# Paged K/V cache loads moved from the SP queue to indirect gathers on the Pool queue, interleaved with the near-mask adds

A Trainium2 kernel in raw Bass, reviewed for correctness before it was run.

## The reference

~~~python
import math
import jax, jax.numpy as jnp
from jax import lax
import numpy as np
D_MODEL = 1024
BATCH = 1
SEQ = 1024
DEPTH = 1
DEC_BATCH = 8
DEC_SEQ = 8
PAST_LEN = 4096
PAGE_SIZE = 128
D_MIX = D_MODEL
D_ATTN = D_MIX // 2
D_CONV = D_MIX - D_ATTN
HEAD_DIM = 64
N_HEADS = D_ATTN // HEAD_DIM
N_IDX_HEADS = 8
IDX_DIM = 32
TOPK_MAX = 256
CONV_WIDTH = 3
D_FF = 4 * D_MODEL
N_BUCKETS = 32
MAX_DISTANCE = 128
Q_BLOCK = 128
EPS = 1e-6
ATTN_SCALE = HEAD_DIM ** -0.5
INDEX_SCALE = (IDX_DIM ** -0.5) * (N_IDX_HEADS ** -0.5)
SPLITS = (D_ATTN, D_ATTN, D_ATTN,
          N_IDX_HEADS * IDX_DIM, IDX_DIM,
          N_IDX_HEADS,
          D_CONV, D_CONV, D_CONV)
D_IN = sum(SPLITS)
kernel_name = "hymba_dsa_shortconv_decode_step"
def rmsnorm(x, g):
    xf = x.astype(jnp.float32)
    y = xf * lax.rsqrt(jnp.mean(xf * xf, axis=-1, keepdims=True) + EPS)
    return (y * g.astype(jnp.float32)).astype(x.dtype)
def t5_bucket(dist):
    n = jnp.maximum(dist, 0)
    max_exact = N_BUCKETS // 2
    nf = jnp.maximum(n, 1).astype(jnp.float32)
    large = max_exact + (jnp.log(nf / max_exact) / math.log(MAX_DISTANCE / max_exact)
                         * (N_BUCKETS - max_exact)).astype(jnp.int32)
    large = jnp.minimum(large, N_BUCKETS - 1)
    return jnp.where(n < max_exact, n, large)
def project(xn, w_in):
    b, t = xn.shape[:2]
    z = xn @ w_in
    q, k, v, qi, ki, wi, bg, cg, h = jnp.split(z, list(np.cumsum(SPLITS)[:-1]), axis=-1)
    q = q.reshape(b, t, N_HEADS, HEAD_DIM)
    k = k.reshape(b, t, N_HEADS, HEAD_DIM)
    v = v.reshape(b, t, N_HEADS, HEAD_DIM)
    qi = qi.reshape(b, t, N_IDX_HEADS, IDX_DIM)
    return q, k, v, qi, ki, wi, bg, cg, h
def indexer_scores(qi, wi, ki):
    s = jnp.einsum('bthd,bsd->bths', qi, ki).astype(jnp.float32)
    return jnp.einsum('bths,bth->bts', jax.nn.relu(s), wi.astype(jnp.float32)) * INDEX_SCALE
def select_keys(scores, q_pos, n_sel):
    k_pos = jnp.arange(scores.shape[-1], dtype=jnp.int32)
    scores = jnp.where(k_pos[None, None, :] <= q_pos[None, :, None], scores, -jnp.inf)
    return lax.top_k(scores, n_sel)[1].astype(jnp.int32)
def gather_rows(src, idx):
    return jax.vmap(lambda s_, i_: s_[i_])(src, idx)
def sparse_attend(q, k_sel, v_sel, q_pos, k_pos, rel_bias):
    logits = jnp.einsum('bthd,btkhd->bhtk', q, k_sel).astype(jnp.float32) * ATTN_SCALE
    dist = q_pos[None, :, None] - k_pos
    bias = rel_bias[t5_bucket(dist)].astype(jnp.float32)
    logits = logits + bias.transpose(0, 3, 1, 2)
    logits = jnp.where((dist >= 0)[:, None], logits, -1e30)
    p = jax.nn.softmax(logits, axis=-1).astype(v_sel.dtype)
    out = jnp.einsum('bhtk,btkhd->bthd', p, v_sel)
    return out.reshape(q.shape[0], q.shape[1], D_ATTN)
def prompt_attention(q, k, v, qi, ki, wi, rel_bias):
    b, s = q.shape[:2]
    n_sel = min(TOPK_MAX, s // 4)
    nb = s // Q_BLOCK
    def block(args):
        qb, qib, wib, pos = args
        idx = select_keys(indexer_scores(qib, wib, ki), pos, n_sel)
        return sparse_attend(qb, gather_rows(k, idx), gather_rows(v, idx), pos, idx, rel_bias)
    to_blocks = lambda a: a.reshape(b, nb, Q_BLOCK, *a.shape[2:]).swapaxes(0, 1)
    pos = jnp.arange(s, dtype=jnp.int32).reshape(nb, Q_BLOCK)
    out = lax.map(block, (to_blocks(q), to_blocks(qi), to_blocks(wi), pos))
    return out.swapaxes(0, 1).reshape(b, s, D_ATTN)
def sample_attention(q, k_new, v_new, qi, ki_new, wi, cache_k, cache_v, cache_kidx,
                     page_table, rel_bias):
    db, t = q.shape[:2]
    past = page_table.shape[1] * PAGE_SIZE
    n_sel = min(TOPK_MAX, (past + t) // 4)
    ki_past = cache_kidx[page_table].reshape(db, past, IDX_DIM)
    ki_all = jnp.concatenate([ki_past, ki_new], axis=1)
    q_pos = past + jnp.arange(t, dtype=jnp.int32)
    idx = select_keys(indexer_scores(qi, wi, ki_all), q_pos, n_sel)
    in_past = idx < past
    pidx = jnp.minimum(idx, past - 1)
    phys = jax.vmap(lambda pt, i: pt[i])(page_table, pidx // PAGE_SIZE)
    off = pidx % PAGE_SIZE
    nidx = jnp.clip(idx - past, 0, t - 1)
    def gather(cache, new):
        return jnp.where(in_past[..., None, None], cache[phys, off], gather_rows(new, nidx))
    return sparse_attend(q, gather(cache_k, k_new), gather(cache_v, v_new), q_pos, idx, rel_bias)
def conv_mixer(bg, cg, h, prev, conv_w):
    u = cg * h
    up = jnp.concatenate([prev.astype(u.dtype), u], axis=1)
    t = u.shape[1]
    y = up[:, 0:t] * conv_w[0]
    for j in range(1, CONV_WIDTH):
        y = y + up[:, j:j + t] * conv_w[j]
    return bg * y, up[:, -(CONV_WIDTH - 1):]
def out_and_mlp(x, a, b, w_out, g_mlp, w_up, w_down):
    x = x + jnp.concatenate([a, b], axis=-1) @ w_out
    hn = rmsnorm(x, g_mlp)
    return x + jnp.square(jax.nn.relu(hn @ w_up)) @ w_down
def setup_inputs(seed: int = 0) -> dict:
    key = jax.random.key(seed)
    ks = jax.random.split(key, 20)
    n_pages = PAST_LEN // PAGE_SIZE
    in_use = DEC_BATCH * n_pages
    n_phys = in_use + max(1, in_use // 4)
    f32 = jnp.float32
    nrm = lambda k, shape, s=1.0: (jax.random.normal(k, shape, f32) * s)
    page_table = jax.random.permutation(ks[0], n_phys)[:in_use].reshape(DEC_BATCH, n_pages).astype(jnp.int32)
    return {
        "x_prompt": nrm(ks[1], (BATCH, SEQ, D_MODEL)),
        "x_sample": nrm(ks[2], (DEC_BATCH, DEC_SEQ, D_MODEL)),
        "cache_k": nrm(ks[3], (DEPTH, n_phys, PAGE_SIZE, N_HEADS, HEAD_DIM)),
        "cache_v": nrm(ks[4], (DEPTH, n_phys, PAGE_SIZE, N_HEADS, HEAD_DIM)),
        "cache_kidx": nrm(ks[5], (DEPTH, n_phys, PAGE_SIZE, IDX_DIM)),
        "state_conv": nrm(ks[6], (DEPTH, DEC_BATCH, CONV_WIDTH - 1, D_CONV)),
        "page_table": page_table,
        "rel_bias": nrm(ks[7], (N_BUCKETS, N_HEADS), 0.5),
        "g_mix": 1.0 + nrm(ks[8], (DEPTH, D_MODEL), 0.01),
        "w_in": nrm(ks[9], (DEPTH, D_MODEL, D_IN), D_MODEL ** -0.5),
        "conv_w": nrm(ks[10], (DEPTH, CONV_WIDTH, D_CONV), CONV_WIDTH ** -0.5),
        "w_out": nrm(ks[11], (DEPTH, D_MIX, D_MODEL), D_MIX ** -0.5),
        "g_mlp": 1.0 + nrm(ks[12], (DEPTH, D_MODEL), 0.01),
        "w_up": nrm(ks[13], (DEPTH, D_MODEL, D_FF), D_MODEL ** -0.5),
        "w_down": nrm(ks[14], (DEPTH, D_FF, D_MODEL), D_FF ** -0.5),
        "g_final": 1.0 + nrm(ks[15], (D_MODEL,), 0.01),
    }
def reference(x_prompt, x_sample, cache_k, cache_v, cache_kidx, state_conv, page_table,
              rel_bias, g_mix, w_in, conv_w, w_out, g_mlp, w_up, w_down, g_final):
    xp, xs = x_prompt, x_sample
    kp_l, vp_l, kip_l, cp_l = [], [], [], []
    ks_l, vs_l, kis_l, cs_l = [], [], [], []
    for l in range(DEPTH):
        q, k, v, qi, ki, wi, bg, cg, h = project(rmsnorm(xp, g_mix[l]), w_in[l])
        a = prompt_attention(q, k, v, qi, ki, wi, rel_bias)
        zeros = jnp.zeros((xp.shape[0], CONV_WIDTH - 1, D_CONV), xp.dtype)
        b, conv_p = conv_mixer(bg, cg, h, zeros, conv_w[l])
        xp = out_and_mlp(xp, a, b, w_out[l], g_mlp[l], w_up[l], w_down[l])
        kp_l.append(k); vp_l.append(v); kip_l.append(ki); cp_l.append(conv_p)
        q, k, v, qi, ki, wi, bg, cg, h = project(rmsnorm(xs, g_mix[l]), w_in[l])
        a = sample_attention(q, k, v, qi, ki, wi, cache_k[l], cache_v[l], cache_kidx[l],
                             page_table, rel_bias)
        b, conv_s = conv_mixer(bg, cg, h, state_conv[l], conv_w[l])
        xs = out_and_mlp(xs, a, b, w_out[l], g_mlp[l], w_up[l], w_down[l])
        ks_l.append(k); vs_l.append(v); kis_l.append(ki); cs_l.append(conv_s)
    y_prompt = rmsnorm(xp, g_final)
    y_sample = rmsnorm(xs, g_final)
    k_prompt = jnp.stack(kp_l); v_prompt = jnp.stack(vp_l)
    kidx_prompt = jnp.stack(kip_l); conv_prompt = jnp.stack(cp_l)
    k_sample = jnp.stack(ks_l); v_sample = jnp.stack(vs_l)
    kidx_sample = jnp.stack(kis_l); conv_sample = jnp.stack(cs_l)
    return (y_prompt, y_sample, k_prompt, v_prompt, kidx_prompt, conv_prompt,
            k_sample, v_sample, kidx_sample, conv_sample)
_drawn_inputs = setup_inputs
def setup_inputs(seed=0):
    import zlib
    import numpy as np
    out = dict(_drawn_inputs(seed))
    spreads = {}
    factors = {}
    for name, (base, spread) in spreads.items():
        noise = np.random.default_rng([zlib.crc32(name.encode()), seed]).standard_normal(out[name].shape)
        drawn = base * np.exp(spread * noise) if base else spread * noise
        out[name] = __import__('jax').numpy.asarray(drawn.astype(out[name].dtype))
    for name, factor in factors.items():
        out[name] = (out[name] * factor).astype(out[name].dtype)
    return out
~~~

## The kernel before

This version passed the check below.

Parts that the change does not touch are left out, as marked.

~~~python
from contextlib import ExitStack
import numpy as np
import concourse.bass as bass
from concourse import mybir
from concourse.alu_op_type import AluOpType as ALU
ACT = mybir.ActivationFunctionType
F32 = mybir.dt.float32
F32R = mybir.dt.float32r
I32 = mybir.dt.int32
BF16 = mybir.dt.bfloat16
U16 = mybir.dt.uint16
U8 = mybir.dt.uint8
AX = mybir.AxisListType.X
ds = bass.ds
P = 128
D = 1024
KT = D // P
SEQ = 1024
NB = SEQ // P
DB, DS = 8, 8
SMP = DB * DS
TOK = SEQ + SMP
PAST, PAGE = 4096, 128
NPG = PAST // PAGE
NPAIR = NPG // 2
H, HD = 8, 64
IH, ID = 8, 32
DA = H * HD
DC = D - DA
FF = 4 * D
TOPK = 256
NBUCK, MAXDIST = 32, 128
EPS = 1e-6
SCALE_Q = HD ** -0.5
SCALE_I = (ID ** -0.5) * (IH ** -0.5)
NEG = -1e30
LOW = -3.4028234663852886e38
TILES = [(t * P, min(P, TOK - t * P)) for t in range((TOK + P - 1) // P)]
NT = len(TILES)
CH = [(0, 384), (384, 384), (768, TOK - 768)]
CW = 384
C_Q, C_K, C_V, C_QI = 0, DA, 2 * DA, 3 * DA
C_KI = C_QI + IH * ID
C_BG = C_KI + ID + IH
C_CG, C_H = C_BG + DC, C_BG + 2 * DC
NIDX = ID + IH
DIN = C_H + DC
FIRST = TOPK // P
SEGW = [(i + 1) * P for i in range(FIRST, NB)]
NEWC = 2 * NPG * P // 4
SEGW.append(NEWC + SMP)
NSEG = len(SEGW)
SEGO = [sum(SEGW[:s]) for s in range(NSEG)]
SMPSEG = NSEG - 1
SCW = sum(SEGW)
TIEBITS = 13
R_GMIX, R_GMLP, R_GFIN, R_CW, R_ST = 0, KT, 2 * KT, 3 * KT, 3 * KT + 3 * (DC // P)
NROWS = R_ST + DB * 2 * (DC // P)
XW, LIMIT = KT * TOK, 52712
SBUF_BASE = 16512
K_ID, K_ONE, K_FREE, K_M01, K_NF, K_CAUS, K_SQ = 0, 128, 256, 384, 448, 512, 768
KW = 784
def build_constants():
# ... lines 64 to 99 left out
            ohs[:, t, i, :] = bucket(dist)[None, :] == np.arange(NBUCK)[:, None]
    col = np.arange(NEWC)
    cpair, ckg, cpg = col // 1024, (col % 1024) // 32, col % 32
    rank = np.zeros((P, NEWC + SMP), np.float32)
    key = (cpg * PAGE + ckg * 4 + cpair * 2)[None, :] + (r // 64)[:, None]
    rank[:, :NEWC] = PAST + DS - key
    rank[:64, NEWC:] = PAST + DS - (PAST + np.arange(SMP) % DS)[None, :]
    sel = np.zeros((P, DB, P), np.float32)
    for b in range(DB):
        sel[r, b, (r // 64) * 64 + b * 8 + r % 8] = 1.0
    ints = np.zeros((P, 64), np.int32)
    ints[:, :31] = 1 << (30 - np.arange(31))
    return {"c_main": c, "c_ohp": ohp, "c_ohs": ohs.reshape(NBUCK, -1), "c_rank": rank.astype(np.uint16),
            "c_sel": sel.reshape(P, -1), "c_seld": seld.reshape(P, -1), "c_bd": own_head.astype(np.uint16), "c_ints": ints,
            "c_tie": np.broadcast_to(2.0 ** (TIEBITS - 1 - np.arange(16, dtype=np.float32)), (P, 16)).copy()}
UNITS = []
for t in range(NT + 1):
    if t < NT:
        UNITS.append(("idx", t, "dve"))
    if t:
        UNITS.append(("kit", t - 1, "dve"))
        if t - 1 >= FIRST:
            UNITS += [("qt", (t - 1, g), "act") for g in range(2)]
UNITS.append(("qd", 0, "dve"))
UNITS += [("v", t, "act") for t in range(NT)]
for t in range(NT):
    UNITS.append(("k", t, "act"))
# ... lines 127 to 134 left out
NFIRST = next(u for u, x in enumerate(UNITS) if x[0] == "v")
UPOS = {(k, x): u for u, (k, x, _) in enumerate(UNITS)}
UCNT = []
# ... lines 138 to 141 left out
NPB = 6
LAST_OF_SLAB = {2: ("k", NT - 1), 3: ("q", (3, 2)), 4: ("bg", (0, 2)), 5: ("bg", (1, 2))}
VLAG = 10
LGN = NB * H
NSTEP = LGN + VLAG + 1
NTILE = DB * NPAIR
STEP_MAX = {H * (b + 1): b for b in range(DB)}
STEP_SUM = {H * (b + 1) + 2: b for b in range(DB)}
STEP_OUT = {H * (b + 1) + VLAG: b for b in range(DB)}
# ... lines 151 to 154 left out
STEP_MASK = {H * (s + FIRST - 1) + 1 + part: (s, part) for s in range(NB - FIRST) for part in range(5)}
STEP_ROW = {H * (i + 1) + 1: i for i in range(NB)}
STEP_TURN = {H * (i + 1) + 2: i for i in range(NB)}
def build(nc, a, outs):
    ctx = ExitStack()
    with ctx:
        def sem(name):
            return ctx.enter_context(nc.semaphore(name))
        def at(name, lo, n, dtype=F32):
            return nc.alloc_sbuf_tensor_at(name, [P, n], dtype, offset=SBUF_BASE + 4 * lo).ap()
        x_region = at("x_region", 0, XW)
# ... lines 166 to 170 left out
        psum = ctx.enter_context(nc.psum_tensor("psum", [P, 8, 512], F32))
        btab = nc.dram_tensor("bias_scratch", [H, P, 383], F32).ap()
        wscr = nc.dram_tensor("wi_scratch", [SMP, IH], F32).ap()
        top = [0]
        def place(n, at=None):
            if at is None:
                at = top[0]
                top[0] += n
            return span(at, at + n), at
        def v3(ap, **k):
            return ap.rearrange("p (a b) -> p a b", **k)
        xT_, XAT = place(KT * TOK)
# ... lines 183 to 226 left out
        V_, VAT = place(NT * DA)
        V = v3(V_, a=NT)
        QIAT = top[0]
# ... lines 230 to 239 left out
        HR = (top[0] + 7) // 8 * 8 - 8 - 2 * CW
# ... lines 241 to 246 left out
        RQ_, _ = place(512, KTAT + 3072)
        RQ = RQ_.rearrange("p (q h r) -> p q h r", q=DS, h=H)
# ... lines 249 to 253 left out
        WB_, _ = place(1024, KTAT + 2048)
        WB = v3(WB_, a=DB)
        SEL_, _ = place(1024, KTAT + 3072)
        SEL = v3(SEL_, a=DB)
# ... lines 258 to 271 left out
        SC, SCAT = place(SCW, XAT)
# ... lines 273 to 276 left out
        RANK = span(QIAT, QIAT + 1056).bitcast(U16)
        TZ = span(QIAT + 1056, QIAT + 2112).bitcast(U16)
        cum = span(NTAT + 8192, NTAT + 8704).bitcast(U16)
        TM = span(QIAT, QIAT + 1056).bitcast(BF16)
        QB_, _ = place(2048, QIAT + 1056)
        QB = QB_.rearrange("p (b a c) -> p b a c", b=DB, a=4)
# ... lines 283 to 295 left out
        LW = NPAIR * P + SMP
        L_, LAT = place(2 * LW, XAT + SEGO[SMPSEG])
        L = v3(L_, a=2)
# ... lines 299 to 315 left out
        HW_ = 4 * CW
        hrelu = v3(at("hrelu", HR, 2 * CW), a=2)
        MB = (KTAT + 7) // 8 * 8
# ... lines 319 to 341 left out
        bs_done, mnear_ready, lg_ready, lg_max = sem("bs_done"), sem("mnear_ready"), sem("lg_ready"), sem("lg_max")
        p_ready, pt_ready, pt_act, pt_dve = sem("p_ready"), sem("pt_ready"), sem("pt_act"), sem("pt_dve")
        pv_done, arow_ready, arow_turned, blk_done = sem("pv_done"), sem("arow_ready"), sem("arow_turned"), sem("blk_done")
        seld_in, pd_ready, pd_done, od_ready = sem("seld_in"), sem("pd_ready"), sem("pd_done"), sem("od_ready")
        rq_ready, mx_ready, kt_used = sem("rq_ready"), sem("mx_ready"), sem("kt_used")
        qb_ready, k_used, v_used, kt_ready = sem("qb_ready"), sem("k_used"), sem("v_used"), sem("kt_ready")
        kt_act, kt_dve, folded, l_done = sem("kt_act"), sem("kt_dve"), sem("folded"), sem("l_done")
        exp_done = sem("exp_done")
        wout_in, x2_turned, x2_dve, x2_act = sem("wout_in"), sem("x2_turned"), sem("x2_dve"), sem("x2_act")
        wup_in, wdn_in, wo_ready, wo_done = sem("wup_in"), sem("wdn_in"), sem("wo_ready"), sem("wo_done")
        up_ready, h_ready, dn_ready, y_done = sem("up_ready"), sem("h_ready"), sem("dn_ready"), sem("y_done")
        wup_hi, wup_lo, wdn_hi, wdn_lo, h_act = sem("wup_hi"), sem("wup_lo"), sem("wdn_hi"), sem("wdn_lo"), sem("h_act")
        pool_turns, qb_zero = sem("pool_turns"), sem("qb_zero")
        y_turned, up_relu, yr_act, yr_dve = sem("y_turned"), sem("up_relu"), sem("yr_act"), sem("yr_dve")
        x_in = [sem(f"x_in{t}") for t in range(NT)]
        x2_in = [sem(f"x2_in{t}") for t in range(NT)]
        slab_in = [sem(f"slab_in{n}") for n in range(8)]
        kring_in = [sem(f"kring_in{s}") for s in range(4)]
        vring_in = [sem(f"vring_in{s}") for s in range(4)]
        kst = [sem("k_stored0"), sem("k_stored1")]
        yst = [sem("y_stored0"), sem("y_stored1")]
        block = ctx.enter_context(nc.Block())
        w_in_v = a["w_in"].rearrange("l (k p) c -> p (l k) c", p=P)
        w_up_v = a["w_up"].rearrange("l (k p) c -> p (l k) c", p=P)
        w_dn_v = a["w_down"].rearrange("l (f p) c -> p (l f) c", p=P)
# ... lines 367 to 370 left out
        ys = outs[1].rearrange("b s d -> (b s) d")
        def rows_of(big, smp, t):
            o, w = TILES[t]
            return big[o:o + w, :] if t < NB else smp
        kp = outs[2].rearrange("l b s h d -> (l b s) (h d)")
        vp = outs[3].rearrange("l b s h d -> (l b s) (h d)")
        kip = outs[4].rearrange("l b s d -> (l b s) d")
        cp = outs[5].rearrange("l b s d -> (l b s) d")
        ks = outs[6].rearrange("l b s h d -> (l b s) (h d)")
        vs = outs[7].rearrange("l b s h d -> (l b s) (h d)")
        kis = outs[8].rearrange("l b s d -> (l b s) d")
        cs = outs[9].rearrange("l b s d -> (l b s) d")
        ck = a["cache_k"].rearrange("l n (r k) h d -> (l n) r (k h d)", k=2)
        cv = a["cache_v"].rearrange("l n (r k) h d -> (l n) r (k h d)", k=2)
        cki = a["cache_kidx"].rearrange("l n r d -> (l n) (r d)")
        NIX = (NB - FIRST + 1) * IH
        ptc, tot = [], 0
        for n in range(LGN):
            ptc.append(tot)
            tot += 1 if n // H < 4 else 2
        pcount = [0]
        for n in range(LGN):
            pcount.append(pcount[-1] + (1 if n // H >= 4 else 0))
        def stat_bank(r, c):
            return c if r == 0 else 6 + c % 2
        GROUP = [(kind, c, j) for kind, c in (("up", 0), ("up", 1), ("down", 0), ("up", 2), ("down", 1), ("down", 2))
                 for j in range(4 if kind == "up" else KT)]
        GCNT = [sum(x[0] == kind for x in GROUP[:u]) for u, (kind, _, _) in enumerate(GROUP)]
        @block.sync
        def _(sp):
# ... lines 401 to 403 left out
            for r0, src in ((R_GMIX, a["g_mix"].rearrange("l (r c) -> (l r) c", c=P)),
# ... lines 405 to 407 left out
                            (R_ST, a["state_conv"].rearrange("l b s (r c) -> (l b s r) c", c=P))):
                sp.dma_start(krow_[r0:r0 + src.shape[0], 0:P], src).then_inc(rows_in, 16)
            for t in range(2, NT):
                sp.dma_start(xrow[t][0:TILES[t][1], :], rows_of(xp, xs, t)).then_inc(x_in[t], 16)
            sp.dma_start(ptb, a["page_table"].rearrange("b g -> (b g)").rearrange("(o n) -> o n", o=1)
                         .broadcast_to([P, DB * NPG])).then_inc(ptab_in, 16)
            sp.dma_start(pgidx, a["page_table"].rearrange("b g -> (b g)").rearrange("(c p) -> p c", p=P), allow_slow_non_contiguous=True).then_inc(pgidx_in, 16)
            sp.dma_start(rbd[0:NBUCK, :], a["rel_bias"]).then_inc(rb_in, 16)
            sp.dma_start(rb31[0:NBUCK, :], a["rel_bias"][NBUCK - 1:NBUCK, :].broadcast_to([NBUCK, H])).then_inc(rb_in, 16)
            sp.dma_start(ohp[0:NBUCK, :], a["c_ohp"]).then_inc(ohp_in, 16)
            sp.dma_start(ohs[0:NBUCK, :], a["c_ohs"]).then_inc(ohs_in, 16)
            sp.dma_start(ints, a["c_ints"]).then_inc(ptab_in, 16)
            sp.dma_start(tieb, a["c_tie"]).then_inc(ptab_in, 16)
            def load_slab(n):
                if n == 0:
                    sp.dma_start(slab[:, 0, :, 0:IH * ID + NIDX], w_in_v[:, :, C_QI:C_QI + IH * ID + NIDX]).then_inc(slab_in[0], 16)
                elif n < 4:
                    c0 = (C_V, C_K, C_Q)[n - 1]
                    sp.dma_start(slab[:, n % 2, :, :], w_in_v[:, :, c0:c0 + 512]).then_inc(slab_in[n], 16)
                else:
                    for g, c0 in enumerate((C_CG, C_H, C_BG)):
                        c0 += (n - 4) * P
                        sp.dma_start(slab[:, n % 2, :, g * P:(g + 1) * P], w_in_v[:, :, c0:c0 + P]).then_inc(slab_in[n], 16)
            load_slab(0)
            load_slab(1)
            sp.wait_ge(bt_sb, 1)
            sp.dma_start(btab, btsb[0:H, :].rearrange("h (o c) -> h o c", o=1).broadcast_to([H, P, 383])).then_inc(bt_out, 16)
            sp.wait_ge(wi_ready, 1)
            sp.dma_start(wscr, wis[0:SMP, NT - 1, :]).then_inc(wi_out, 16)
# ... lines 437 to 439 left out
            for k in range(2):
                for h in range(IH):
                    sp.dma_start(wcol[k * 64 + h * 8:k * 64 + h * 8 + 8, :],
                                 wscr[:, h].rearrange("(b q) -> q b", b=DB), allow_slow_non_contiguous=True).then_inc(wi_in, 16)
            sp.wait_ge(pj_ready, NFIRST)
            load_slab(2)
            sp.wait_ge(pj_ready, UPOS[("v", NT - 1)] + 1)
            load_slab(3)
            sp.wait_ge(si_sum, 32)
            sp.dma_start(RANK, a["c_rank"]).then_inc(rank_in, 16)
            for n in range(4, 8):
                sp.wait_ge(pj_ready, UPOS[LAST_OF_SLAB[n - 2]] + 1)
                load_slab(n)
            sp.dma_start(own_head_u, a["c_bd"]).then_inc(seld_in, 16)
            sp.wait_ge(kst[1], 16 * 4)
            sp.dma_start(seld_u, a["c_seld"]).then_inc(seld_in, 16)
            sp.wait_ge(pj_ready, len(UNITS))
            sp.wait_ge(bt_out, 16)
            sp.dma_start(nbias, bass.AP(btab.tensor, P - 1, [[382, P], [383 * P, H], [1, 2 * P]])).then_inc(nbias_in, 16)
            sp.wait_ge(ptab_in, 48)
            def pages(i, src, ring, ring_in, used):
                _, ids = nc.values_load_multi_w_load_instructions(
                    ptb[0:1, ds(i * 8, 8)], engines=[mybir.EngineType.SP], min_val=0, max_val=src.shape[0] - 1,
                    skip_runtime_bounds_check_because="the page table holds indices of physical pages")
                for s in range(4):
                    sp.wait_ge(used, i * 4 + s + 1)
                    for g in range(2):
                        sp.dma_start(ring[64 * g:64 * g + 64, s, :, :],
                                     src[ds(ids[2 * s + g], 1), :, :].rearrange("o r (k d) -> (o r) k d", k=2)).then_inc(ring_in[s], 16)
            with sp.Fori(0, VLAG // 2) as i:
                pages(i, ck, kring, kring_in, k_used)
            with sp.Fori(VLAG // 2, LGN // 2) as i:
                pages(i, ck, kring, kring_in, k_used)
                pages(i - VLAG // 2, cv, vring, vring_in, v_used)
            with sp.Fori(LGN // 2, LGN // 2 + 2) as i:
                pages(i - VLAG // 2, cv, vring, vring_in, v_used)
            sp.wait_ge(pv_done, LGN)
            sp.wait_ge(kt_used, NTILE)
            for t in range(NT):
                sp.dma_start(xrow2[t][0:TILES[t][1], :], rows_of(xp, xs, t)).then_inc(x2_in[t], 16)
            with sp.Fori(LGN // 2 + 2, NSTEP // 2) as i:
                pages(i - VLAG // 2, cv, vring, vring_in, v_used)
            sp.dma_start(wout, w_out_v).then_inc(wout_in, 16)
            sp.wait_ge(x2_turned, 2 * NT)
            sp.dma_start(wu_full, w_up_v[:, :, 0:512]).then_inc(wup_in, 16)
            sp.wait_ge(wo_ready, 3 * KT)
            sp.dma_start(wd_full, w_dn_v[:, 0:4, :]).then_inc(wdn_in, 16)
            with sp.Fori(1, 8) as g:
                sp.wait_ge(up_ready, g * 12)
                sp.dma_start(wu_full, w_up_v[:, :, ds(g * 512, 512)]).then_inc(wup_in, 16)
                sp.wait_ge(dn_ready, g * 24)
                sp.dma_start(wd_full, w_dn_v[:, ds(g * 4, 4), :]).then_inc(wdn_in, 16)
            for t in range(NT):
                sp.wait_ge(yr_act, t + 1)
# ... lines 494 to 498 left out
        def _(pool):
# ... lines 500 to 503 left out
            pool.wait_ge(x_turned, 2 * NT)
            pool.indirect_dma_start(kx, None, cki, bass.IndirectOffsetOnAxis(ap=pgidx[:, 0:1], axis=0)).then_inc(kx_in, 16)
            pool.wait_ge(idx_act, NT)
            for t in range(NT):
# ... lines 508 to 513 left out
            pool.wait_ge(kx_turned, 8)
            pool.indirect_dma_start(kx, None, cki, bass.IndirectOffsetOnAxis(ap=pgidx[:, 1:2], axis=0)).then_inc(kx_in, 16)
            for t in range(NT):
                pool.wait_ge(pj_act, UCNT[UPOS[("v", t)]])
                pool.dma_start(rows_of(vp, vs, t), V[0:TILES[t][1], t, :]).then_inc(vst, 16)
            for t in range(NT):
                store_k(t)
            pool.wait_ge(sel_done, 1)
            pool.memset(QB_, 0.0).then_inc(qb_zero, 1)
            pool.wait_ge(urow_ready, 1)
            pool.dma_start(cp, urow_[0:2, :]).then_inc(ust, 16)
            pool.dma_start(cs, urow_[2:18, :]).then_inc(ust, 16)
            pool.wait_ge(nbias_in, 16)
            for i in range(NB):
                c0 = P if i == 0 else 0
                if i >= FIRST:
                    pool.wait_ge(sel_done, i - FIRST + 2)
                m = (const[:, K_CAUS + c0:K_CAUS + 2 * P] if i < FIRST
                     else seg[i - FIRST][:, (i - 1) * P:(i + 1) * P])
                for h in range(H):
                    if i:
                        pool.wait_ge(lg_max, H * (i - 1) + h + 1)
                    pool.tensor_tensor(mnear[:, h, c0:2 * P], nbias[:, h, c0:2 * P], m, ALU.add).then_inc(mnear_ready, 1)
            with pool.Fori(0, 8) as g:
                pool.wait_ge(wup_hi, g + 1)
                pool.sem_inc(pool_turns, 1)
                pool.tensor_tensor(wu_lo, wu_full, wu_hi, ALU.subtract).then_inc(wup_lo, 1)
                pool.wait_ge(wdn_in, g * 16 + 16)
                pool.sem_inc(pool_turns, 1)
                pool.tensor_copy(wd_hi, wd_full).then_inc(wdn_hi, 1)
                pool.wait_ge(wdn_hi, g + 1)
                pool.sem_inc(pool_turns, 1)
                pool.tensor_tensor(wd_lo, wd_full, wd_hi, ALU.subtract).then_inc(wdn_lo, 1)
            pool.wait_ge(kist, 16 * NT)
            pool.wait_ge(vst, 16 * NT)
# ... lines 549 to 552 left out
        def _(act):
# ... lines 554 to 573 left out
            def unit(u):
                kind, x, e = UNITS[u]
                b = bank(u % NPB)
                if kind == "idx":
                    act.wait_ge(pj_ready, u + 1)
                    w = TILES[x][1]
                    ins = act.activation(kiw[0:w, x, :], b[0:w, IH * ID:IH * ID + NIDX], ACT.Copy)
                    if x >= FIRST:
                        if x >= FIRST + 2:
                            act.wait_ge(pj_ready, UPOS[("qt", (x - 2, 1))] + 1)
                        q = b[0:w, 0:IH * ID].rearrange("p (h o d) -> p h o d", h=IH, o=1)
                        ins = act.activation(qrep[0:w, x % 2, :, 0:2, :], q.broadcast_to([w, IH, 2, ID]), ACT.Copy)
# ... lines 586 to 589 left out
                if e != "act":
                    return
                act.wait_ge(pj_ready, u + 1)
                if kind == "qt":
                    t, g = x
# ... lines 595 to 601 left out
                elif kind == "k":
# ... lines 603 to 606 left out
                    if x >= 2:
                        act.wait_ge(pj_ready, UPOS[("kt", x - 2)] + 1)
                        act.wait_ge(kst[x % 2], 16 * (x // 2))
                    ins = act.activation(krow[0:w, x % 2, :], b[0:w, :], ACT.Copy)
# ... lines 611 to 635 left out
            for half in range(2):
                for g in range(0, 8, 2):
                    if half:
                        act.wait_ge(si_ready, 16)
                    act.wait_ge(kx_turned, 8 * half + g + 1)
                    act.activation(kiTc[:, 4 * g:4 * g + 4, :], bank(6).rearrange("p (a b) -> p a b", a=4), ACT.Copy).then_inc(kc_act, 1)
                for n in range(16 * half, 16 * half + 16):
# ... lines 643 to 729 left out
        def _(pe):
# ... lines 731 to 768 left out
            def unit(u):
# ... lines 770 to 810 left out
                else:
# ... lines 812 to 821 left out
                    for k in range(KT):
                        i = pe.matmul(b[:, 0:w], slab[:, s, k, col:col + P], nT[:, k, o:o + w], start=(k == 0), stop=(k == KT - 1))
                i.then_inc(pj_ready, 1)
            for u in range(NFIRST):
                unit(u)
# ... lines 827 to 841 left out
            for half in range(2):
                pe.wait_ge(kx_in, 16 * (half + 1))
                for g in range(8):
                    q = 8 * half + g
# ... lines 846 to 850 left out
                    i.then_inc(kx_turned, 1)
                pe.wait_ge(kc_act, 4 * (half + 1))
                pe.wait_ge(kc_dve, 4 * (half + 1))
                def sums(n):
                    pe.wait_ge(si_relu, n + 1)
# ... lines 856 to 870 left out
            for ch in range(4):
                i = pe.transpose(bank(6)[0:18, ch * P:(ch + 1) * P], ulast[:, ch, :], ident)
            i.then_inc(ulast_turned, 1)
            pe.wait_ge(pj_act, _n["act"])
            pe.wait_ge(pj_dve, _n["dve"])
            pe.wait_ge(urow_ready, 1)
            pe.wait_ge(sel_done, 1)
            pe.wait_ge(seld_in, 32)
            pe.wait_ge(qb_ready, 1)
            bank6, bank2 = [None], [None]
            def k_turn(m):
                s = m % 4
                pe.wait_ge(kring_in[s], 32 * (m // 4 + 1))
                for kk in range(2):
                    if m:
                        pe.wait_ge((kt_act, kt_dve)[kk], m)
                    for k in range(4):
                        i = pe.transpose(bank(4 + kk)[:, k * P:(k + 1) * P], kring[:, s, kk, k * P:(k + 1) * P], ident)
                    i.then_inc((kt_ready, k_used)[kk], 1)
            def k_masks(n):
                b, c0 = n // H, 2 * n % NPAIR * P
                bias = n % H == H - 1
                pe.matmul(bank(6)[:, 0:2 * P], seld[:, b, :], TM[:, c0:c0 + 2 * P], start=True, stop=False, skip_group_check=True)
                if bias:
                    pe.matmul(bank(6)[:, P:2 * P], ident, bS_[:, 0:P], start=False, stop=False, skip_group_check=True)
# ... lines 896 to 931 left out
                bank2[0] = (pd_done, j + 1)
            def vals(n, tt):
                j = n - VLAG
                m = 2 * j + tt
                b, s = m // NPAIR, m % 4
                pe.wait_ge(pd_done, j + 1)
                if m % NPAIR == 0:
                    if b:
                        pe.wait_ge(od_ready, b)
                    for g in range(4):
                        pe.matmul(bank(7)[32 * g:32 * g + 32, 0:256], PTd[0:SMP, n % 2, 256 + 32 * g:288 + 32 * g],
                                  V[0:SMP, NT - 1, 256 * (g % 2):256 * (g % 2) + 256], start=True, stop=False)
                pe.wait_ge(vring_in[s], 32 * (m // 4 + 1))
                for g in range(4):
                    kk, hh = divmod(g, 2)
                    i = pe.matmul(bank(7)[32 * g:32 * g + 32, 0:256], PTd[:, n % 2, tt * P + 32 * g:tt * P + 32 * g + 32],
                                  vring[:, s, kk, 256 * hh:256 * hh + 256],
                                  start=False, stop=(m % NPAIR == NPAIR - 1))
                i.then_inc(v_used, 1)
            def logits(n):
                i_, h = divmod(n, H)
                w = (i_ + 1) * P
                if n:
                    pe.wait_ge(lg_max, n)
                r0 = 64 * (h % 2)
                for c in range(0, w, 512):
# ... lines 958 to 983 left out
            for n in range(NSTEP):
# ... lines 985 to 990 left out
                if n < LGN:
                    if n % H == 0:
                        pe.wait_ge(mnear_ready, 1)
                    logits(n)
                if VLAG <= n < LGN + VLAG:
# ... lines 996 to 1111 left out
        def _(dve):
# ... lines 1113 to 1166 left out
            def unit(u):
# ... lines 1168 to 1172 left out
                if kind == "h":
# ... lines 1174 to 1191 left out
                    for j in range(3):
# ... lines 1193 to 1199 left out
                        else:
                            dve.scalar_tensor_tensor(out=yp_, in0=ubuf[:, 2:2 + SEQ], scalar=cw, in1=yp_, op0=ALU.mult, op1=ALU.add)
                            dve.scalar_tensor_tensor(out=ys_, in0=usm[:, :, 2:10], scalar=cw, in1=ys_, op0=ALU.mult, op1=ALU.add).then_inc(conv_done, 1)
                            dve.wait_ge(conv_done, ch + 1)
                else:
# ... lines 1205 to 1214 left out
            for x in range(NT + 1):
# ... lines 1216 to 1219 left out
                if x:
                    u = UPOS[("kit", x - 1)]
                    dve.wait_ge(pj_ready, u + 1)
                    o, w = TILES[x - 1]
                    dve.tensor_copy(kst4[:, o:o + w], bank(u % NPB)[:, 0:w]).then_inc(pj_dve, 1)
            u = UPOS[("qd", 0)]
            dve.wait_ge(pj_ready, u + 1)
            for kk in range(4):
                i = dve.tensor_copy(QiBD[kk * 32:kk * 32 + 32, :, kk, :, :],
                                    bank(u % NPB)[kk * 32:kk * 32 + 32, :].rearrange("p (h b q) -> p b h q", h=IH, b=DB))
            i.then_inc(pj_dve, 1)
            dve.tensor_scalar(wis[:, 0:NB, :], kiw[:, 0:NB, ID:NIDX], SCALE_I, None, ALU.mult).then_inc(dve_step, 1)
            dve.tensor_scalar(wis[0:SMP, NB, :], kiw[0:SMP, NB, ID:NIDX], SCALE_I, None, ALU.mult).then_inc(wi_ready, 1)
            steps[1] += 1
            dve.wait_ge(dve_step, steps[1])
            dve.wait_ge(wi_ready, 1)
            dve.memset(seg[SMPSEG][64:128, NEWC:NEWC + SMP], LOW)
            for n in range(NIX):
# ... lines 1238 to 1243 left out
                if h == 0:
                    dve.tensor_scalar(dst, v, wis[0:r, blk, h:h + 1], None, ALU.mult).then_inc(ix_acc, 1)
                else:
                    dve.wait_ge(ix_acc, n)
                    dve.scalar_tensor_tensor(out=dst, in0=v, scalar=wis[0:r, blk, h:h + 1], in1=dst, op0=ALU.mult, op1=ALU.add).then_inc(ix_acc, 1)
            dve.wait_ge(ix_acc, NIX)
            new = seg[SMPSEG][0:SMP, NEWC:NEWC + SMP]
# ... lines 1251 to 1253 left out
            dve.wait_ge(sel_in, 16)
            dve.tensor_tensor(WB, SEL, wcol.rearrange("p (b o) -> p b o", o=1).broadcast_to([P, DB, P]), ALU.mult).then_inc(wb_ready, 1)
            for half in range(2):
                for g in range(1, 8, 2):
                    if half:
                        dve.wait_ge(si_ready, 16)
                    dve.wait_ge(kx_turned, 8 * half + g + 1)
                    dve.tensor_copy(kiTc[:, 4 * g:4 * g + 4, :], bank(7).rearrange("p (a b) -> p a b", a=4)).then_inc(kc_dve, 1)
            dve.wait_ge(si_sum, 32)
# ... lines 1263 to 1265 left out
            dve.wait_ge(sc_out, 1)
            dve.wait_ge(causal_done, NB - FIRST)
            candi, thri, gei = cand.bitcast(I32), thr.bitcast(I32), ge.bitcast(I32)
            link(dve.memset(cand, 0.0))
# ... lines 1270 to 1289 left out
                    for k in range(2):
                        steps[0], steps[1] = it * (2 * per), base + k * per
                        body(it * 2 + (lo + k))
                        assert steps[1] == base + (k + 1) * per, (steps, base)
                steps[0], steps[1] = 0, base + (hi - lo) * per
            def bit(it):
                link(dve.tensor_tensor(candi, thri, ints[:, ds(it, 1)].broadcast_to([P, NSEG]), ALU.bitwise_xor))
                count(ALU.is_ge, cand)
                link(dve.scalar_tensor_tensor(out=gei, in0=cnt, scalar=float(TOPK), in1=ints[:, ds(it, 1)].broadcast_to([P, NSEG]),
                                              op0=ALU.is_ge, op1=ALU.mult))
                link(dve.tensor_tensor(thri, thri, gei, ALU.bitwise_xor))
            dve.wait_ge(ptab_in, 48)
            loop(0, 22, 6, bit)
            loop(22, 24, 6, bit)
            conv_in(0)
            loop(24, 25, 6, bit)
            conv_out(0)
            loop(25, 28, 6, bit)
            conv_in(1)
            loop(28, 29, 6, bit)
            conv_out(1)
            loop(29, 31, 6, bit)
            count(ALU.is_gt, thr)
            link(dve.tensor_scalar(need, cnt, -1.0, float(TOPK), ALU.mult, ALU.add))
            conv_in(2)
# ... lines 1315 to 1336 left out
            dve.memset(TM[64:128, NEWC:NEWC + SMP], NEG)
            dve.tensor_scalar(TM[0:64, NEWC:NEWC + SMP], smp[0:64, NEWC:NEWC + SMP], -1.0, -NEG, ALU.add, ALU.mult).then_inc(sel_done, 1)
            conv_out(3)
            dve.wait_ge(ulast_turned, 1)
            dve.wait_ge(kst[0], 16 * 5)
            dve.wait_ge(kst[1], 16 * 4)
            dve.tensor_copy(urow_[0:18, :], bank(6)[0:18, :]).then_inc(urow_ready, 1)
            dve.wait_ge(qb_zero, 1)
            for e in range(2):
                for k in range(4):
# ... lines 1347 to 1350 left out
            def prompt_mask(s, part):
# ... lines 1352 to 1358 left out
                elif part == 2:
                    link(dve.scalar_tensor_tensor(out=e, in0=cu, scalar=need[:, s:s + 1], in1=e, op0=ALU.is_gt, op1=ALU.mult))
                elif part == 3:
                    link(dve.scalar_tensor_tensor(out=seg[s], in0=seg[s], scalar=th, in1=e, op0=ALU.is_lt, op1=ALU.add))
                else:
                    dve.tensor_scalar(seg[s], seg[s], NEG, None, ALU.mult).then_inc(sel_done, 1)
            def logit_max(n):
                i_, h = divmod(n, H)
                w = (i_ + 1) * P
                dve.wait_ge(lg_ready, n + 1)
                if n:
                    dve.wait_ge(lg_max, n)
                if h == 0:
                    dve.wait_ge(mnear_ready, H * i_ + H)
                    if i_ >= FIRST:
                        dve.wait_ge(sel_done, i_ - FIRST + 2)
                if n >= 2:
                    dve.wait_ge(pt_ready, ptc[n - 1])
                if n >= 4:
                    dve.wait_ge(p_ready, n - 3)
                v = psum[:, 0:2, :].rearrange("p a b -> p (a b)")
                far = max(0, w - 2 * P)
                c0 = 2 * P - (w - far)
                pr = prob[:, n % 2, :]
                if far:
                    m = seg[i_ - FIRST][:, 0:far]
                    dve.tensor_tensor_reduce(pr[:, 0:far], v[:, 0:far], m, 1.0, LOW, ALU.add, ALU.max, mm[:, 0:1]).then_inc(dve_step, 1)
                    steps[1] += 1
                    link(dve.tensor_tensor_reduce(pr[:, far:w], v[:, far:w], mnear[:, h, c0:2 * P], 1.0, LOW, ALU.add, ALU.max, mm[:, 1:2]))
                    dve.tensor_reduce(nmx[:, n % 4:n % 4 + 1], mm, AX, ALU.max, negate=True).then_inc(lg_max, 1)
                else:
                    link(dve.tensor_tensor_reduce(pr[:, far:w], v[:, far:w], mnear[:, h, c0:2 * P], 1.0, LOW, ALU.add, ALU.max, mm[:, 1:2]))
                    dve.tensor_scalar(nmx[:, n % 4:n % 4 + 1], mm[:, 1:2], -1.0, None, ALU.mult).then_inc(lg_max, 1)
            def turn(n):
                i_, h = divmod(n, H)
# ... lines 1394 to 1398 left out
            def block_row(i_):
# ... lines 1400 to 1406 left out
                dve.tensor_tensor(arow.rearrange("p (h d) -> p h d", h=H), bank(3).rearrange("p (h d) -> p h d", h=H),
                                  rinv8.rearrange("p (h o) -> p h o", o=1).broadcast_to([P, H, HD]), ALU.mult).then_inc(arow_ready, 1)
            def block_cols(i_):
                dve.wait_ge(arow_turned, i_ + 1)
                dve.tensor_copy(mixT[:, 0:4, i_ * P:(i_ + 1) * P], bank(2).rearrange("p (a b) -> p a b", a=4)).then_inc(blk_done, 1)
            def kt_evac(m):
                dve.wait_ge(k_used, m + 5)
                if m >= 2:
                    dve.wait_ge(kt_used, m - 1)
                dve.tensor_copy(KTb[:, (2 * m + 1) % 4, :, :], bank(5).rearrange("p (a b) -> p a b", a=4)).then_inc(kt_dve, 1)
            def swap_halves(src):
                dve.tensor_copy(dsw[0:64, :], src[64:128, :])
                link(dve.tensor_copy(dsw[64:128, :], src[0:64, :]))
# ... lines 1420 to 1437 left out
            for n in range(NSTEP):
                if n in STEP_OUT:
                    b = STEP_OUT[n]
                    dve.wait_ge(v_used, NPAIR * (b + 1) + 4)
                    dve.scalar_tensor_tensor(out=od, in0=bank(7)[:, 0:256], scalar=drs[:, b % 2:b % 2 + 1],
                                             in1=own_head, op0=ALU.mult, op1=ALU.mult).then_inc(od_ready, 1)
                if n in STEP_MAX:
# ... lines 1445 to 1448 left out
                    link(dve.tensor_tensor(dmx, dmx, dsw, ALU.max))
                    dve.tensor_scalar(dneg[:, b % 2:b % 2 + 1], dmx, -1.0, None, ALU.mult).then_inc(mx_ready, 1)
                if n in STEP_SUM:
                    b = STEP_SUM[n]
# ... lines 1453 to 1512 left out
NAMES = ["x_prompt", "x_sample", "cache_k", "cache_v", "cache_kidx", "state_conv", "page_table", "rel_bias",
         "g_mix", "w_in", "conv_w", "w_out", "g_mlp", "w_up", "w_down", "g_final"]
OUTS = [(1, SEQ, D), (DB, DS, D), (1, 1, SEQ, H, HD), (1, 1, SEQ, H, HD), (1, 1, SEQ, ID), (1, 1, 2, DC),
        (1, DB, DS, H, HD), (1, DB, DS, H, HD), (1, DB, DS, ID), (1, DB, 2, DC)]
def kernel(**inputs):
# ... lines 1518 to 1523 left out
    for n, v in given.items():
        arrays[f"in_{n}"] = v
        aps[n] = nc.dram_tensor(f"in_{n}", v.shape, mybir.dt.from_np(v.dtype), kind="ExternalInput").ap()
    outs = [nc.dram_tensor(f"out_{i}", s, F32, kind="ExternalOutput").ap() for i, s in enumerate(OUTS)]
# ... lines 1528 to 1531 left out
~~~

## The change

Each pair of K or V cache pages used to be fetched by two SP DMAs whose page numbers were loaded into registers. Now one indirect gather on the Pool queue fetches all 128 rows of a pair. The vector engine turns the page table in place into row numbers (`page * 64 + r % 64`). The Pool program alternates these gathers with the `mnear` adds head by head, and `logit_max` waits for its own head's mask instead of the whole block's.

~~~diff
--- before.py
+++ after.py
@@ -108,11 +108,14 @@
     for b in range(DB):
         sel[r, b, (r // 64) * 64 + b * 8 + r % 8] = 1.0
     ints = np.zeros((P, 64), np.int32)
     ints[:, :31] = 1 << (30 - np.arange(31))
+    tie = np.zeros((P, 16), np.float32)
+    tie[:, :TIEBITS] = 2.0 ** (TIEBITS - 1 - np.arange(TIEBITS))
+    tie[:, 15] = r % 64
     return {"c_main": c, "c_ohp": ohp, "c_ohs": ohs.reshape(NBUCK, -1), "c_rank": rank.astype(np.uint16),
             "c_sel": sel.reshape(P, -1), "c_seld": seld.reshape(P, -1), "c_bd": own_head.astype(np.uint16), "c_ints": ints,
-            "c_tie": np.broadcast_to(2.0 ** (TIEBITS - 1 - np.arange(16, dtype=np.float32)), (P, 16)).copy()}
+            "c_tie": tie}
 UNITS = []
 for t in range(NT + 1):
     if t < NT:
         UNITS.append(("idx", t, "dve"))
@@ -350,9 +353,9 @@
         wout_in, x2_turned, x2_dve, x2_act = sem("wout_in"), sem("x2_turned"), sem("x2_dve"), sem("x2_act")
         wup_in, wdn_in, wo_ready, wo_done = sem("wup_in"), sem("wdn_in"), sem("wo_ready"), sem("wo_done")
         up_ready, h_ready, dn_ready, y_done = sem("up_ready"), sem("h_ready"), sem("dn_ready"), sem("y_done")
         wup_hi, wup_lo, wdn_hi, wdn_lo, h_act = sem("wup_hi"), sem("wup_lo"), sem("wdn_hi"), sem("wdn_lo"), sem("h_act")
-        pool_turns, qb_zero = sem("pool_turns"), sem("qb_zero")
+        pool_turns, qb_zero, rows_of_pages = sem("pool_turns"), sem("qb_zero"), sem("rows_of_pages")
         y_turned, up_relu, yr_act, yr_dve = sem("y_turned"), sem("up_relu"), sem("yr_act"), sem("yr_dve")
         x_in = [sem(f"x_in{t}") for t in range(NT)]
         x2_in = [sem(f"x2_in{t}") for t in range(NT)]
         slab_in = [sem(f"slab_in{n}") for n in range(8)]
@@ -379,10 +382,10 @@
         ks = outs[6].rearrange("l b s h d -> (l b s) (h d)")
         vs = outs[7].rearrange("l b s h d -> (l b s) (h d)")
         kis = outs[8].rearrange("l b s d -> (l b s) d")
         cs = outs[9].rearrange("l b s d -> (l b s) d")
-        ck = a["cache_k"].rearrange("l n (r k) h d -> (l n) r (k h d)", k=2)
-        cv = a["cache_v"].rearrange("l n (r k) h d -> (l n) r (k h d)", k=2)
+        ck = a["cache_k"].rearrange("l n (r k) h d -> (l n r) (k h d)", k=2)
+        cv = a["cache_v"].rearrange("l n (r k) h d -> (l n r) (k h d)", k=2)
         cki = a["cache_kidx"].rearrange("l n r d -> (l n) (r d)")
         NIX = (NB - FIRST + 1) * IH
         ptc, tot = [], 0
         for n in range(LGN):
@@ -455,31 +458,12 @@
             sp.dma_start(seld_u, a["c_seld"]).then_inc(seld_in, 16)
             sp.wait_ge(pj_ready, len(UNITS))
             sp.wait_ge(bt_out, 16)
             sp.dma_start(nbias, bass.AP(btab.tensor, P - 1, [[382, P], [383 * P, H], [1, 2 * P]])).then_inc(nbias_in, 16)
-            sp.wait_ge(ptab_in, 48)
-            def pages(i, src, ring, ring_in, used):
-                _, ids = nc.values_load_multi_w_load_instructions(
-                    ptb[0:1, ds(i * 8, 8)], engines=[mybir.EngineType.SP], min_val=0, max_val=src.shape[0] - 1,
-                    skip_runtime_bounds_check_because="the page table holds indices of physical pages")
-                for s in range(4):
-                    sp.wait_ge(used, i * 4 + s + 1)
-                    for g in range(2):
-                        sp.dma_start(ring[64 * g:64 * g + 64, s, :, :],
-                                     src[ds(ids[2 * s + g], 1), :, :].rearrange("o r (k d) -> (o r) k d", k=2)).then_inc(ring_in[s], 16)
-            with sp.Fori(0, VLAG // 2) as i:
-                pages(i, ck, kring, kring_in, k_used)
-            with sp.Fori(VLAG // 2, LGN // 2) as i:
-                pages(i, ck, kring, kring_in, k_used)
-                pages(i - VLAG // 2, cv, vring, vring_in, v_used)
-            with sp.Fori(LGN // 2, LGN // 2 + 2) as i:
-                pages(i - VLAG // 2, cv, vring, vring_in, v_used)
             sp.wait_ge(pv_done, LGN)
             sp.wait_ge(kt_used, NTILE)
             for t in range(NT):
                 sp.dma_start(xrow2[t][0:TILES[t][1], :], rows_of(xp, xs, t)).then_inc(x2_in[t], 16)
-            with sp.Fori(LGN // 2 + 2, NSTEP // 2) as i:
-                pages(i - VLAG // 2, cv, vring, vring_in, v_used)
             sp.dma_start(wout, w_out_v).then_inc(wout_in, 16)
             sp.wait_ge(x2_turned, 2 * NT)
             sp.dma_start(wu_full, w_up_v[:, :, 0:512]).then_inc(wup_in, 16)
             sp.wait_ge(wo_ready, 3 * KT)
@@ -522,19 +506,36 @@
             pool.memset(QB_, 0.0).then_inc(qb_zero, 1)
             pool.wait_ge(urow_ready, 1)
             pool.dma_start(cp, urow_[0:2, :]).then_inc(ust, 16)
             pool.dma_start(cs, urow_[2:18, :]).then_inc(ust, 16)
-            pool.wait_ge(nbias_in, 16)
-            for i in range(NB):
+            def page_pair(m, src, ring, ring_in, used):
+                pool.wait_ge(used, m + 1)
+                pool.indirect_dma_start(ring[:, m % 4].rearrange("p k d -> p (k d)"), None, src,
+                                        bass.IndirectOffsetOnAxis(ap=ptb[:, 2 * m:2 * m + 1], axis=0)).then_inc(ring_in[m % 4], 16)
+            def near_mask(i, h):
                 c0 = P if i == 0 else 0
-                if i >= FIRST:
-                    pool.wait_ge(sel_done, i - FIRST + 2)
                 m = (const[:, K_CAUS + c0:K_CAUS + 2 * P] if i < FIRST
                      else seg[i - FIRST][:, (i - 1) * P:(i + 1) * P])
-                for h in range(H):
-                    if i:
-                        pool.wait_ge(lg_max, H * (i - 1) + h + 1)
-                    pool.tensor_tensor(mnear[:, h, c0:2 * P], nbias[:, h, c0:2 * P], m, ALU.add).then_inc(mnear_ready, 1)
+                if i >= FIRST and h == 0:
+                    pool.wait_ge(sel_done, i - FIRST + 2)
+                if i:
+                    pool.wait_ge(lg_max, H * (i - 1) + h + 1)
+                pool.tensor_tensor(mnear[:, h, c0:2 * P], nbias[:, h, c0:2 * P], m, ALU.add).then_inc(mnear_ready, 1)
+            pool.wait_ge(pj_ready, len(UNITS))
+            pool.wait_ge(rows_of_pages, 2)
+            for m in range(4):
+                page_pair(m, ck, kring, kring_in, k_used)
+            pool.wait_ge(nbias_in, 16)
+            for h in range(H):
+                near_mask(0, h)
+            for n in range(-2, LGN + VLAG - 2):
+                for m in (2 * n + 4, 2 * n + 5):
+                    if 4 <= m < NTILE:
+                        page_pair(m, ck, kring, kring_in, k_used)
+                    if m >= 2 * VLAG:
+                        page_pair(m - 2 * VLAG, cv, vring, vring_in, v_used)
+                if 0 <= n < LGN - H:
+                    near_mask(n // H + 1, n % H)
             with pool.Fori(0, 8) as g:
                 pool.wait_ge(wup_hi, g + 1)
                 pool.sem_inc(pool_turns, 1)
                 pool.tensor_tensor(wu_lo, wu_full, wu_hi, ALU.subtract).then_inc(wup_lo, 1)
@@ -879,9 +880,9 @@
             pe.wait_ge(qb_ready, 1)
             bank6, bank2 = [None], [None]
             def k_turn(m):
                 s = m % 4
-                pe.wait_ge(kring_in[s], 32 * (m // 4 + 1))
+                pe.wait_ge(kring_in[s], 16 * (m // 4 + 1))
                 for kk in range(2):
                     if m:
                         pe.wait_ge((kt_act, kt_dve)[kk], m)
                     for k in range(4):
@@ -940,9 +941,9 @@
                         pe.wait_ge(od_ready, b)
                     for g in range(4):
                         pe.matmul(bank(7)[32 * g:32 * g + 32, 0:256], PTd[0:SMP, n % 2, 256 + 32 * g:288 + 32 * g],
                                   V[0:SMP, NT - 1, 256 * (g % 2):256 * (g % 2) + 256], start=True, stop=False)
-                pe.wait_ge(vring_in[s], 32 * (m // 4 + 1))
+                pe.wait_ge(vring_in[s], 16 * (m // 4 + 1))
                 for g in range(4):
                     kk, hh = divmod(g, 2)
                     i = pe.matmul(bank(7)[32 * g:32 * g + 32, 0:256], PTd[:, n % 2, tt * P + 32 * g:tt * P + 32 * g + 32],
                                   vring[:, s, kk, 256 * hh:256 * hh + 256],
@@ -1298,8 +1299,12 @@
                 link(dve.scalar_tensor_tensor(out=gei, in0=cnt, scalar=float(TOPK), in1=ints[:, ds(it, 1)].broadcast_to([P, NSEG]),
                                               op0=ALU.is_ge, op1=ALU.mult))
                 link(dve.tensor_tensor(thri, thri, gei, ALU.bitwise_xor))
             dve.wait_ge(ptab_in, 48)
+            pages = ptb.rearrange("p (t g) -> p t g", g=2)
+            for g in range(2):
+                half = slice(64 * g, 64 * g + 64)
+                dve.tensor_scalar(pages[half, :, 0], pages[half, :, g], 64.0, tieb[half, 15:16], ALU.mult, ALU.add).then_inc(rows_of_pages, 1)
             loop(0, 22, 6, bit)
             loop(22, 24, 6, bit)
             conv_in(0)
             loop(24, 25, 6, bit)
@@ -1367,12 +1372,11 @@
                 w = (i_ + 1) * P
                 dve.wait_ge(lg_ready, n + 1)
                 if n:
                     dve.wait_ge(lg_max, n)
-                if h == 0:
-                    dve.wait_ge(mnear_ready, H * i_ + H)
-                    if i_ >= FIRST:
-                        dve.wait_ge(sel_done, i_ - FIRST + 2)
+                dve.wait_ge(mnear_ready, n + 1)
+                if h == 0 and i_ >= FIRST:
+                    dve.wait_ge(sel_done, i_ - FIRST + 2)
                 if n >= 2:
                     dve.wait_ge(pt_ready, ptc[n - 1])
                 if n >= 4:
                     dve.wait_ge(p_ready, n - 3)
~~~

## The check

The check is the build for the chip, then a run in the instruction-level simulator with its race detector on. The run must end, and the outputs must be finite and agree with the reference within bounds. The ways it can end:

A. it passes
B. a data race: two accesses to the same memory (SBUF, PSUM or DRAM) that nothing orders, a PSUM bank conflict among them
C. a semaphore race: a wait that different increments can meet, or an increment or clear that is not ordered with a wait and can change what the wait sees
D. deadlock or hang: instructions wait on each other for ever, whether the build finds the cycle, the simulator stops, or the run times out
E. NaN or inf turns up in an output or on the way
F. wrong values: finite, but they differ from the reference by more than the check allows
G. a read of memory that was never written or still holds another tile's data, or an access out of bounds
H. the build refuses the kernel: no space, an operand or instruction that the hardware rules do not allow, or a check of the builder such as low-precision accumulation
I. the chip stops the program with an error

## The review, before the run

**Row indices: safe.** `ptb` is broadcast to all partitions, and the vector engine has passed `dve.wait_ge(ptab_in, 48)` before it rewrites the table. The two `tensor_scalar` ops touch partitions 0–63 and 64–127, so they do not overlap. Values stay near 20,000, exact in fp32. Column 15 of `c_tie` lies outside the 13 tie bits. Pool waits `rows_of_pages` 2, and both increments exist. The new `ck`/`cv` views have 64 rows of 1024 floats per page, which matches.

**Ring counts: safe.** One gather adds 16, and `k_turn` and `vals` now wait `16 * (m // 4 + 1)`. Pair m+4 waits `used >= m + 5`, so a slot is refilled only after its read. The `n` loop covers K pairs 4–127 and V pairs 0–127.

**Mask counts: safe.** Eight `near_mask(0, h)` plus 56 more make 64 increments, against `mnear_ready >= n + 1`. The overwrite of `mnear[:, h]` is held by `lg_max`.

**SP: doubtful.** `wout` used to follow the last V-page waits (`v_used >= 128`). It now follows only `pv_done` and `kt_used`. `vals` still reads `V[0:SMP, NT - 1, ...]` at step 66 for the last batch. If `wout` overlays that tile, this is a race, but only late in the run. The layout lines are not shown.

**Pool program order: least trust.** Pool is one in-order program, and it now holds both the gathers and `pool.wait_ge(sel_done, i - FIRST + 2)`. Previously SP kept feeding the rings while Pool waited for a selection mask.

- At iteration n, Pool issues K pairs 2n+4 and 2n+5. From n = 8 it also issues V pairs 2n−16 and 2n−15. Both serve PE step n+2, so the lead is two steps.
- Iteration n = 8 issues K 20, 21 and V 0, 1, then calls `near_mask(2, 0)`, the first call with `i >= FIRST`. It waits `sel_done >= 2`.
- The first `sel_done` comes from building `TM`. The second comes from `prompt_mask(0, 4)`. `STEP_MASK` puts that at `H*(0+2-1)+1+4` = step 13 of the vector engine's loop.
- PE step 10 uses V 0, 1 and, at two pairs a step as `k_masks` indexes them, K 20, 21. Step 11 needs K 22, 23, and `vals(11, 0)` needs V pair 2 through `pe.wait_ge(vring_in[s], 16 * (m // 4 + 1))`. Those gathers belong to Pool iteration 9, behind the blocked wait.
- PE therefore stops in step 11 and never issues `logits(12)`.
- The vector engine cannot pass `logit_max(12)`, which waits `lg_ready >= 13`. Its `kt_evac(22)` also waits `k_used >= 27`, which needs `k_turn(22)`. It never reaches step 13, so `sel_done` stays at 1.

The cycle is: Pool waits for the vector engine's step 13, the vector engine waits for PE step 12, and PE waits for a gather behind Pool's wait. Four ring slots give two steps of slack, but the mask arrives five steps after Pool asks for it. An unseen shift of one step in the vector loop would not close that gap. The same gap exists at every later block: the request is at 8i−8 and the mask at 8i−3.

The per-head `mnear_ready` wait does not help, because the add for head 0 of block 2 is needed only at step 16. Placing `near_mask` several iterations later, after the mask step, would break the cycle.

**Other early failures.** The indirect gather has the same form as the existing `kx` gather, so a build refusal is unlikely. Overwriting `kring` is ordered by `pj_ready`, `urow_ready` and `k_used`. Numerics are unchanged.

Chances: A 6%, B 5%, C 1%, D 83%, E 1%, F 1%, G 1%, H 2%, I 0%.

Forecast: D.

## The result

The version deadlocked.

~~~text
DeadlockException: Deadlock detected!
simulate(): machine quiescent with 5 timeline(s) still parked — deadlock:
  core 0 I-13373: parked on SemWait { wait: SyncWait { sync_type: semaphore, id: 175, ant_name: Some("k_used"), wait_mode: sem_ge_imm, wait_value: Some(27), wait_reg: None }, receive_overhead_ns: 11 }
  core 0 I-155: parked on SemWait { wait: SyncWait { sync_type: semaphore, id: 163, ant_name: Some("pv_done"), wait_mode: sem_ge_imm, wait_value: Some(64), wait_reg: None }, receive_overhead_ns: 0 }
  core 0 I-2099: parked on SemWait { wait: SyncWait { sync_type: semaphore, id: 177, ant_name: Some("kt_ready"), wait_mode: sem_ge_imm, wait_value: Some(23), wait_reg: None }, receive_overhead_ns: 4 }
  core 0 I-434: parked on SemWait { wait: SyncWait { sync_type: semaphore, id: 148, ant_name: Some("sel_done"), wait_mode: sem_ge_imm, wait_value: Some(2), wait_reg: None }, receive_overhead_ns: 8 }
  core 0 I-5318: parked on SemWait { wait: SyncWait { sync_type: semaphore, id: 235, ant_name: Some("kring_in2"), wait_mode: sem_ge_imm, wait_value: Some(96), wait_reg: None }, receive_overhead_ns: 12 }
  Core 0: PE waits for PL, PL waits for DVE, DVE waits for PE.
  The program has branches, so an instruction said to be still to come may never run.
  Core 0: PE is stuck at I-5318 (EventSemaphore, just before kernel.py:889): kring_in2 (Sem235) is 80 and must be >= 96. PL I-439 (DMACopy, kernel.py:512) would add 16, but comes 3 instructions after I-434, where PL is stuck; 26 more instructions would add to it.
  Core 0: PL is stuck at I-434 (EventSemaphore, just before kernel.py:522): sel_done (Sem148) is 1 and must be >= 2. DVE I-13424 (TensorScalarPtr, kernel.py:1369) would add 1, but comes 32 instructions after I-13373, where DVE is stuck; 5 more instructions would add to it.
  Core 0: DVE is stuck at I-13373 (EventSemaphore, just before kernel.py:1420): k_used (Sem175) is 26 and must be >= 27. PE I-5327 (Matmult, kernel.py:889) would add 1, but comes 8 instructions after I-5318, where PE is stuck; 105 more instructions would add to it.
  Core 0: ACT is stuck at I-2099 (EventSemaphore, just before kernel.py:655): kt_ready (Sem177) is 22 and must be >= 23. PE I-5322 (Matmult, kernel.py:889) would add 1, but comes 4 instructions after I-5318, where PE is stuck; 105 more instructions would add to it.
  Core 0: SP is stuck at I-155 (EventSemaphore, just before kernel.py:465): pv_done (Sem163) is 9 and must be >= 64. PE I-5334 (Matmult, kernel.py:982) would add 1, but comes 13 instructions after I-5318, where PE is stuck; 54 more instructions would add to it.
~~~

## The repair

A later version passed the same check. Against the failing version:

~~~diff
--- before.py
+++ after.py
@@ -527,20 +527,21 @@
             pool.wait_ge(nbias_in, 16)
             for h in range(H):
                 near_mask(0, h)
             for n in range(-2, LGN + VLAG - 2):
                 for m in (2 * n + 4, 2 * n + 5):
                     if 4 <= m < NTILE:
                         page_pair(m, ck, kring, kring_in, k_used)
                     if m >= 2 * VLAG:
                         page_pair(m - 2 * VLAG, cv, vring, vring_in, v_used)
-                if 0 <= n < LGN - H:
-                    near_mask(n // H + 1, n % H)
+                if 0 <= n < LGN - H and n % H >= H - 2:
+                    for h in range(H // 2):
+                        near_mask(n // H + 1, n % 2 * (H // 2) + h)
             with pool.Fori(0, 8) as g:
                 pool.wait_ge(wup_hi, g + 1)
                 pool.sem_inc(pool_turns, 1)
                 pool.tensor_tensor(wu_lo, wu_full, wu_hi, ALU.subtract).then_inc(wup_lo, 1)
                 pool.wait_ge(wdn_in, g * 16 + 16)
                 pool.sem_inc(pool_turns, 1)
                 pool.tensor_copy(wd_hi, wd_full).then_inc(wdn_hi, 1)
                 pool.wait_ge(wdn_hi, g + 1)
                 pool.sem_inc(pool_turns, 1)
~~~

## Why

The fault is the place of one wait in Pool's single instruction stream. For n from 0 to 55, `near_mask(n // H + 1, n % H)` runs once per iteration, between the gathers of iteration n and those of iteration n + 1. For `i >= FIRST` and `h == 0` it executes `pool.wait_ge(sel_done, i - FIRST + 2)`. While Pool stands there, no later `page_pair` can be issued.

**Pool.** Iteration n = 8 issues K pairs 2n+4 = 20 and 21, then calls `near_mask(2, 0)`, which needs `sel_done >= 2`. K pair 22 belongs to n = 9 and comes later in code order. The tool agrees: Pool is parked on `sel_done`, which is 1.

**PE.** Slot 2 has been filled with pairs 2, 6, 10, 14 and 18 in turn, so five gathers have brought `kring_in2` to 5 × 16 = 80. `k_turn(22)` waits for 16 × (22 // 4 + 1) = 96, and its transposes come after that wait. The report says 26 further instructions would add to the semaphore, which is the count of pairs 26, 30, ..., 126.

**Vector engine.** `kt_evac(22)` waits `k_used >= 22 + 5 = 27`, and the value is 26. The increment to `sel_done` comes 32 instructions later. The first `sel_done` came from the `TM` line. The second comes from `prompt_mask(0, 4)`, which `STEP_MASK` puts at step 8·(0+2−1)+1+4 = 13. The tool names one increment still to come plus "5 more instructions", six in all, which equals NB − FIRST.

So, in code order, Pool's wait stands before gather 22, PE's wait for gather 22 before the transposes that raise `k_used`, and the vector engine's wait on `k_used` before the mask. Pool waits for the vector engine, the vector engine for PE, and PE for Pool. ACT (`kt_ready`, 22 of 23) and SP (`pv_done`, 9 of 64) are held by PE and take no part in the cycle.

In the version before, SP issued the page loads, so Pool could stand on `sel_done` without starving PE.

**The repair.** The guard `n % H >= H - 2` is what removes the cycle. Mask i is now asked for at n = 8(i−1)+6 = 8i−2, where it was asked for at 8i−8. For i = 2 that is n = 14, whose gathers (K 32, 33 and V 12, 13) precede the call. Those K pairs are the ones `k_masks` uses at step 16, since its column offset is `2 * n % NPAIR * P`. The last part of the mask sits at step 8i−3, here 13. The vector engine can therefore reach it on gathers already issued. In the printed code the add for head h of block i is waited for by `logit_max(8i + h)`, so the later place is still in time.

This cures the ordering rather than silencing the check: the wait itself and its value are unchanged, and the simulator's run ended.

The loop `for h in range(H // 2)` with `n % 2 * (H // 2) + h` keeps all eight heads covered in two iterations. The loop is there for completeness. Whether all eight at n = 8i−2 would also do is not run.

The row-number arithmetic on `ptb`, the `c_tie` column, the new `ck` and `cv` views, the 32-to-16 wait changes, the per-head `mnear_ready` wait and the new place of the `wout` load are the same in the repaired version, which passed. They have nothing to do with the hang.

The evidence does not settle in which step PE calls `k_turn(22)` or the vector engine calls `kt_evac(22)`, since those call lines are left out. The cycle does not depend on it.

## On a chip

It would hang on a chip as well: the engines synchronise through semaphores, and the Trainium skill's "DMA: Bandwidth & Descriptors" says that a DMA's semaphore wait happens on the issuing sequencer before dispatch, so Pool's later gathers, which stand behind its wait in one instruction stream, could not start. The Trainium skill's "Debugging Trainium Hangs" names an unsatisfiable set of semaphore waits as a usual cause of a hang, which the runtime reports as `NRT_TIMEOUT` or as status 1204. No chip run is shown.

## The review in hindsight

The review was right in letter and in cause. The deciding step was to ask what stands behind the first blocking wait in Pool's order: "Those gathers belong to Pool iteration 9, behind the blocked wait." It also placed the mask through `STEP_MASK` at step 13 and compared that with the two steps of slack that four ring slots give. The suggestion to place `near_mask` several iterations later is what the repair does.

Two details are not shown by the run. The review led with "The vector engine cannot pass `logit_max(12)`", but the vector engine was parked in `kt_evac(22)` on `k_used >= 27`. The review gave that wait, with the right number, as its second reason. It also stated "PE therefore stops in step 11" as a fact, though the lines that call `k_turn` are left out; the tool confirms the pair, not the step.

Its doubt about `wout` was marked as dependent on unseen layout. The repaired version keeps that order and passed with the race detector on.

## What to carry to other kernels

When loads move from one engine's queue to another that also does compute, list every wait in the new in-order stream and ask which later load each one holds back. Then find the step at which the awaited increment is made, and compare it with the last step that the loads already issued can feed. If the increment comes later than that and the engine that makes it depends on the held-back loads, the program deadlocks even though every total of increments and waits is right. Moving the wait behind more loads can break the cycle; check that those loads' own slot waits can be met there and that the waiting instruction's result still comes in time.
